# A change to a kernel

A Trainium2 kernel in raw Bass. Each change is traced through the code before it is run; then its result is given, and at the end why.

## The inputs

From the reference program:

~~~python
D_MODEL = 1024
BATCH = 1
SEQ = 512
DEPTH = 2
HEAD_DIM = 64
H_A = D_MODEL // HEAD_DIM
KV_A = 4
G_A = H_A // KV_A
WINDOW_A = 128
BLOCK_A = 128
H_B = D_MODEL // HEAD_DIM
DILATED_GROUPS = ((128, 1), (512, 4), (2048, 16))
N_GROUPS_B = len(DILATED_GROUPS)
BLOCK_B = 64
D_FF = -(-8 * D_MODEL // (3 * 256)) * 256
RMS_EPS = 1e-6
NEG = -1e30
DEPTH_2 = 1
CTX_LEN = 256
GRID_W = 64
H_M = 8
D_HM = 64
W_M = H_M * D_HM
H_R = 8
D_HR = 64
W_R = H_R * D_HR
MIX_W = W_M + W_R
W_LORA = 64
A_LORA = 64
G_LORA = 128
CONV_K = 3
CONV_CH = 2 * W_M + 3 * W_R
SECTION_WIDTHS = (W_M, W_M, W_R, W_R, W_R, W_M, W_M, 4 * H_M, W_LORA, W_LORA, A_LORA, G_LORA)
IN_COLS = sum(SECTION_WIDTHS)
SPLIT_POINTS = tuple(int(v) for v in np.cumsum(SECTION_WIDTHS)[:-1])
CHUNK = 64
N_GROUPS = 4
E_PER_GROUP = 8
N_EXPERTS = N_GROUPS * E_PER_GROUP
TOP_K_IN_GROUP = 2
D_EXPERT = 512
MOE_BLOCK = 256
ALPHA = (2.0 * DEPTH_2) ** 0.25
BETA = (8.0 * DEPTH_2) ** -0.25
DECAY_SCALE = math.exp(-0.5)
def setup_inputs(seed=0):
    out = dict(first_inputs(seed))
    for name, value in second_inputs(seed + 1).items():
        if name != "x":
            out[name + "_2"] = value
    return out
def setup_inputs(seed=0):
    import zlib
    import numpy as np
    out = dict(_drawn_inputs(seed))
    spreads = {}
    factors = {'norm_mix': 3.337,
     'sink_a': 21.344,
     'ctx_2': 3.955,
     'c_ctx_2': 3.542,
     'm_bias_i_2': 14.157,
     'm_bias_f_2': 2.698,
     'm_norm_w_2': 4.641,
     'r_kk_2': 138.409,
     'r_ka_2': 3.158,
     'r_norm_w_2': 4.119,
     'r_norm_b_2': 19.394,
     'ln2_b_2': 2.823,
     'rt_g_b_2': 19.681,
     'rt_e_b_2': 14.563}
    for name, (base, spread) in spreads.items():
        noise = np.random.default_rng([zlib.crc32(name.encode()), seed]).standard_normal(out[name].shape)
        drawn = base * np.exp(spread * noise) if base else spread * noise
        out[name] = jnp.asarray(drawn.astype(out[name].dtype))
    for name, factor in factors.items():
        out[name] = (out[name] * factor).astype(out[name].dtype)
    return out
~~~

## The kernel

This version passes the check below. Parts that the changes do not touch are left out, as marked.

~~~python
from contextlib import ExitStack
import numpy as np
import concourse.bass as bass
from concourse import mybir
F32 = mybir.dt.float32
F32R = mybir.dt.float32r
U32 = mybir.dt.uint32
ALU = mybir.AluOpType
ACT = mybir.ActivationFunctionType
AX = mybir.AxisListType
P = 128
D = 1024
DC = D // P
T = 512
TT = T // P
DH = 64
# ... lines 17 to 31 left out
    def __init__(self, ring, stream, loaded, used, units):
        self.ring, self.stream, self.loaded, self.used, self.units = ring, stream, loaded, used, units
        self.at = 0
# ... lines 35 to 55 left out
    def feed(self, sp, units, ahead=RING):
# ... lines 57 to 61 left out
        last = max(0, min(units - RING + ahead, self.units - RING - self.at))
# ... lines 63 to 71 left out
def over(eng, count, step, body, least=2):
# ... lines 73 to 84 left out
    def __init__(self, nc):
        self.nc, self.retired = nc, []
    def semaphores(self, name, names):
        fresh = [self.nc.alloc_semaphore(f"{name}_{n}") for n in names]
        if self.retired:
            self.nc.clear_and_free_semaphores(self.retired)
        self.retired = fresh
        return fresh
class Normed:
    NAMES = ("grown", "h_hi_ready", "h_lo_ready", "summed", "mean_ready", "root_ready", "rstd_ready", "turned", "columns_ready")
    def __init__(self, ctx, nc, c, x, h, gain, name, columns=0, fresh=False):
        self.c, self.x, self.h, self.gain, self.columns, self.fresh = c, x, h, gain, columns, fresh
        self.tmp = ctx.enter_context(nc.sbuf_tensor(f"{name}_grown", [P, 2, T], F32))
        self.squares = ctx.enter_context(nc.sbuf_tensor(f"{name}_squares", [P, 2, T], F32)) if fresh else None
# ... lines 99 to 145 left out
    def tensor(self, pe):
        if self.fresh:
            pe.wait_ge(self.sq.added, DC)
        pe.matmul(self.c.bank[5], self.c.ones[:, :], self.c.squares[:, :], start=True, stop=True).then_inc(self.summed, 1)
# ... lines 150 to 157 left out
    NAMES = ("squared", "added_up")
    def __init__(self, c, x, tmp, semaphores):
        self.c, self.x, self.tmp = c, x, tmp
        self.squared, self.added = semaphores
# ... lines 162 to 175 left out
        def sb(n, shape, dt=F32):
            return ctx.enter_context(nc.sbuf_tensor(f"{name}_{n}", shape, dt))
# ... lines 178 to 185 left out
        gate_done, silu_ready, whole_ready, hidden_hi_ready, hidden_ready, down_done, added, hi_ready, lo_ready = normed.use(rest)
        bank = c.bank
# ... lines 188 to 190 left out
            def _(sp):
                w.feed(sp, units)
            @block.gpsimd
            def _(pool):
                over(pool, units, RING, lambda j, i: w.write_lo(pool, hi_ready, lo_ready, j, i))
# ... lines 196 to 294 left out
        chunk_done, added, hi_ready, lo_ready, o_hi_ready, o_ready, x_back, squared, added_up, stored = c.semaphores(
            name, ("chunk_done", "added", "hi_ready", "lo_ready", "o_hi_ready", "o_ready", "x_back", "squared", "added_up", "stored"))
        sq = Squares(c, x, ctx.enter_context(nc.sbuf_tensor(f"{name}_squares", [P, 2, T], F32)), (squared, added_up))
        bank = c.bank
# ... lines 299 to 310 left out
            def _(pool):
                for n in range(U_OUT):
                    w.write_lo(pool, hi_ready, lo_ready, 0, n)
# ... lines 314 to 354 left out
    bank = c.bank
# ... lines 356 to 359 left out
        chunk_done, copied, v_done, v_copied, hi_ready, lo_ready, scale_loaded, constants_loaded = normed.use(fresh)
        with nc.Block() as block:
            @block.sync
            def _(sp):
                sp.dma_start(scale[0], scale[1]).then_inc(scale_loaded, 16)
                for to, of in constants:
                    sp.dma_start(to, of).then_inc(constants_loaded, 16)
                w.feed(sp, U_QKV_A)
                sp.wait_ge(constants_loaded, 16 * len(constants))
            @block.gpsimd
            def _(pool):
                for n in range(U_QKV_A):
                    w.write_lo(pool, hi_ready, lo_ready, 0, n)
# ... lines 373 to 431 left out
    NAMES = ("cleared", "spread_ready", "pick_ready", "rows_turned", "strips_added", "mod_ready", "mod1_ready")
    def __init__(self, ctx, nc, c, w, cond, bias, mod, mod1):
        def sb(n, shape):
            return ctx.enter_context(nc.sbuf_tensor(f"ada_{n}", shape, F32))
        self.c, self.w, self.cond, self.bias, self.mod, self.mod1 = c, w, cond, bias, mod, mod1
        self.n_out = 6 * DC
        self.groups = U_ADA // 2
        self.spread, self.pick, self.rows = sb("spread", [P, DC, ADA_WIDE]), sb("pick", [P, ADA_WIDE]), sb("rows", [P, self.n_out * P])
    def use(self, semaphores):
        self.cleared, self.spread_ready, self.pick_ready, self.rows_turned, self.strips_added, self.mod_ready, self.mod1_ready = semaphores
# ... lines 442 to 459 left out
        rows = self.rows[:, :].rearrange("p (m q i) -> p q m i", q=ADA_TILES, i=ADA_WIDE)
# ... lines 461 to 469 left out
    def finish(self, dve):
        dve.wait_ge(self.strips_added, 1)
        total = self.c.bank[7][:, 0:2 * self.n_out].rearrange("p (m s) -> p m s", s=2)
        dve.tensor_tensor(self.mod[:, :, :], total, self.bias.unsqueeze(2).broadcast_to([P, self.n_out, 2]), ALU.add).then_inc(self.mod_ready, 1)
        dve.wait_ge(self.mod_ready, 1)
        dve.tensor_scalar(self.mod1[:, :, :], self.mod[:, :, :], 1.0, None, ALU.add).then_inc(self.mod1_ready, 1)
class PairItem:
    def __init__(self, heads, slopes, dist, scores, values, out):
        self.heads, self.slopes, self.dist, self.scores, self.values, self.out = heads, slopes, dist, scores, values, out
        self.keys = dist.shape[-1]
def attention_stage(nc, c, w, items, name, sink, project=None, modulation=None):
    N = len(items)
    WIDE = max(i.keys for i in items)
    DEEP = 2 if WIDE <= T else 1
# ... lines 484 to 487 left out
        def sb(n, shape):
            return ctx.enter_context(nc.sbuf_tensor(f"{name}_{n}", shape, F32))
# ... lines 490 to 519 left out
                def _(sp):
                    w.feed(sp, project.units)
            if modulation:
                @block.sync
                def _(sp):
                    w.feed(sp, U_ADA)
            if project:
                @block.gpsimd
                def _(pool):
                    for n in range(project.units):
                        w.write_lo(pool, hi_ready, lo_ready, 0, n)
# ... lines 531 to 675 left out
    items = []
# ... lines 677 to 679 left out
        rows = [slice(half * DH, (half + 1) * DH) for half in range(2)]
# ... lines 681 to 690 left out
    items = []
    for m in range(DC):
        heads = [2 * m, 2 * m + 1]
        rows = [slice(half * DH, (half + 1) * DH) for half in range(2)]
        cols = [slice(h * DH, (h + 1) * DH) for h in heads]
# ... lines 696 to 708 left out
    def __init__(self, c, h, qk, scale):
        self.c, self.h, self.qk, self.scale = c, h, qk, scale
# ... lines 711 to 724 left out
def values_b_stage(nc, c, w, h, x, gain, v, dist, constants):
    with ExitStack() as ctx:
        normed = Normed(ctx, nc, c, x, h, gain, "v_b", columns=2)
        whole_dist = ctx.enter_context(nc.sbuf_tensor("whole_dist", [P, TT, T + 2 * P], F32))
        copied_act, copied_dve, hi_ready, lo_ready, dist_loaded, dist_ready, constants_loaded = normed.use(c.semaphores(
# ... lines 730 to 734 left out
            def _(sp):
                sp.dma_start(whole_dist[:, :, :], dist[1]).then_inc(dist_loaded, 16)
                for to, of in constants:
                    sp.dma_start(to, of).then_inc(constants_loaded, 16)
                w.feed(sp, U_V_B)
                sp.wait_ge(constants_loaded, 16 * len(constants))
            @block.gpsimd
            def _(pool):
                for n in range(U_V_B):
                    w.write_lo(pool, hi_ready, lo_ready, 0, n)
# ... lines 745 to 797 left out
DM = 512
MC = DM // P
NH = 8
CTX = 256
TA = CTX + T
TAT = TA // P
GRID_W = 64
ROWS = T // GRID_W
# ... lines 806 to 811 left out
U_IN = 16
U_IN_COLUMNS = 14
U_OUT2 = DC * DC // BLOCKS
E_GROUPS, E_EACH = 4, 8
EXPERTS = E_GROUPS * E_EACH
# ... lines 817 to 820 left out
def layer_norm_stage(nc, c, src, dst, n, scale, shift, name, room=None):
    with ExitStack() as ctx:
        if room is None:
            room = ctx.enter_context(nc.sbuf_tensor(f"{name}_room", [P, (DC + 3) * n], F32))
# ... lines 825 to 869 left out
        def _(act):
            for k in range(chunks):
                act.copy(hi[k], src[:, k, :]).then_inc(hi_done, 1)
        @block.vector
        def _(dve):
            for k in range(chunks):
                dve.wait_ge(hi_done, k + 1)
                dve.tensor_tensor(lo[k], src[:, k, :], hi[k].bitcast(F32), ALU.subtract).then_inc(lo_done, 1)
class Entry:
    NAMES = ("zeroed", "mean_ready", "floor_ready", "power_ready", "power_root_ready", "x_scale_ready", "centered", "squared", "square_summed",
             "var_ready", "var_root_ready", "scale_ready", "scaled", "placed", "h_hi_ready", "h_lo_ready", "x_ready", "loaded", "stored")
    def __init__(self, c, x, kept, h, room, gain, scale, shift, pads, loads):
        self.c, self.x, self.kept, self.h, self.scale, self.shift, self.pads, self.loads = c, x, kept, h, scale, shift, pads, loads
        self.z, self.sq = room[:, 0:DC, :], room[:, DC:DC + 2, :]
        self.mean, self.floor, self.x_scale, self.z_scale = (room[:, DC + 2 + n, :] for n in range(4))
        self.gain = lambda k: c.cols[:, gain + k:gain + k + 1]
    def use(self, semaphores):
        (self.zeroed, self.mean_ready, self.floor_ready, self.power_ready, self.power_root_ready, self.x_scale_ready, self.centered, self.squared,
         self.square_summed, self.var_ready, self.var_root_ready, self.scale_ready, self.scaled, self.placed, self.h_hi_ready, self.h_lo_ready,
         self.x_ready, self.loaded, self.stored) = semaphores
    def load(self, sp):
        for to, of in self.loads:
            sp.dma_start(to, of).then_inc(self.loaded, 16)
# ... lines 893 to 898 stand in the diff
        for k in range(DC):
            pe.wait_ge(self.squared, k + 1)
            pe.matmul(self.c.bank[4], self.c.ones[:, :], self.sq[:, k % 2, :], start=(k == 0), stop=(k == DC - 1)).then_inc(self.square_summed, 1)
    def scalar(self, act):
        for k in range(DC):
            act.wait_ge(self.centered, k + 1)
            if k >= 2:
                act.wait_ge(self.square_summed, k - 1)
# ... lines 907 to 916 left out
    def vector(self, dve):
# ... lines 918 to 935 left out
        def low(k):
            dve.wait_ge(self.h_hi_ready, k + 1)
            dve.tensor_tensor(self.h[1][k][:, CTX:TA], self.z[:, k, :], self.h[0][k][:, CTX:TA].bitcast(F32), ALU.subtract).then_inc(self.h_lo_ready, 1)
        for k in range(DC):
            dve.tensor_tensor(self.z[:, k, :], self.z[:, k, :], self.z_scale, ALU.mult).then_inc(self.scaled, 1)
            if k >= 2:
                low(k - 2)
        low(DC - 2)
        low(DC - 1)
        dve.wait_ge(self.power_root_ready, 1)
        dve.reciprocal(self.x_scale, self.x_scale).then_inc(self.x_scale_ready, 1)
        dve.wait_ge(self.x_scale_ready, 1)
# ... lines 948 to 962 stand in the diff
    def complete(eng, n):
        if ends[n]:
            eng.wait_ge(w.used, w.at + chunk_of[n] // 2 + 1)
        else:
            eng.wait_ge(chunk_done, sum(not e for e in ends[:n + 1]))
    def lat(n):
        return c.wide[n % 4][:, 0:T]
    def con(n):
        return c.wide[n % 4][:, T:TA]
    with nc.Block() as block:
# ... lines 973 to 980 stand in the diff
            pool.wait_ge(w.used, w.at + U_IN)
            pool.memset(u.v1[:, :, :, DH:DH + 1], 1.0).then_inc(ones_written, 1)
        @block.tensor
        def _(pe):
            entry.tensor(pe)
            for n, (kind, m) in enumerate(items):
                q = chunk_of[n]
                if kind != "lf" and q % 2 == 0:
                    unit = w.parts(pe, lo_ready, 0, q // 2)
                if n >= 4:
                    pe.wait_ge(copied, n - 3)
                first = P // 2 if kind == "lf" else 0
                wide = P // 2 if kind in ("la", "li", "lf") else P
                parts = [(lat(n), slice(CTX, TA))] + ([(con(n), slice(0, CTX))] if kind not in ("mo", "lg") else [])
                for dst, toks in parts:
                    if n == 0 and toks.start == 0:
                        pe.wait_ge(entry.loaded, 16 * len(entry.loads))
                    for k in range(DC):
                        if n == 0 and toks.start == CTX:
                            pe.wait_ge(entry.h_lo_ready, k + 1)
                        b = (q % 2 * DC + k) * P + first
                        mm = product(pe, dst[0:wide, :], [part[:, b:b + wide] for part in unit], [part[k][:, toks] for part in h],
                                     k == 0, k == DC - 1)
                mm.then_inc(w.used if ends[n] else chunk_done, 1)
            pe.wait_ge(copied, len(items))
            for k in range(DC):
                if k % 4 == 0:
                    unit = w.parts(pe, lo_ready, 0, U_IN_COLUMNS + k // 4)
                for t in range(TAT):
                    mm = product(pe, c.bank[t][:, :], [part[k][:, t * P:(t + 1) * P] for part in h],
# ... lines 1011 to 1016 stand in the diff
                act.wait_ge(convolved, CONV * (m + 1))
                act.activation(u.conv[:, m, :], u.conv[:, m, :], ACT.Silu).then_inc(silu_done, 1)
            w.write_hi(act, hi_ready, 0, 0)
            w.write_hi(act, hi_ready, 0, 1)
            entry.scalar(act)
            act.wait_ge(entry.zeroed, 4)
            act.wait_ge(entry.loaded, 16 * len(entry.loads))
            for n, (kind, m) in enumerate(items):
                complete(act, n)
                if n >= 1 and ends[n - 1] and chunk_of[n] // 2 + 1 < U_IN:
                    w.write_hi(act, hi_ready, 0, chunk_of[n] // 2 + 1)
                if kind == "conv":
                    grid, seq = pads[m % 2]
                    if m >= 2:
                        act.wait_ge(convolved, CONV * (m - 1))
                    act.copy(seq[:, 1:CTX + 1], con(n))
                    act.copy(grid[:, 1:ROWS + 1, 1:GRID_W + 1], lat(n).rearrange("p (r x) -> p r x", x=GRID_W)).then_inc(copied, 1)
                    if 3 <= m < 3 + 2 * MC:
                        silu(m - 3)
                elif kind == "lw":
                    act.activation(u.lw[:, CTX:TA], lat(n), ACT.Tanh)
                    act.activation(u.lw[:, 0:CTX], con(n), ACT.Tanh).then_inc(copied, 1)
                elif kind == "la":
                    act.copy(u.la[0:64, CTX:TA], lat(n)[0:64, :])
                    act.copy(u.la[0:64, 0:CTX], con(n)[0:64, :]).then_inc(copied, 1)
                elif kind == "lg":
                    act.activation(u.lg[:, :], lat(n), ACT.Sigmoid).then_inc(copied, 1)
                elif kind in ("li", "lf"):
                    dst, b = (u.li, u.bias[0:64, 0:1]) if kind == "li" else (u.lf, u.bias[0:64, 1:2])
                    act.activation(dst[:, CTX:TA], lat(n)[0:64, :], ACT.Identity, bias=b)
                    act.activation(dst[:, 0:CTX], con(n)[0:64, :], ACT.Identity, bias=b).then_inc(copied, 1)
# ... lines 1048 to 1053 stand in the diff
        @block.vector
        def _(dve):
            entry.vector(dve)
            for m in range(CONV_CHUNKS):
                grid, seq = pads[m % 2]
                dve.wait_ge(copied, m + 1)
                at = CONV * m
                go = u.conv[:, m, CTX:TA].rearrange("p (r x) -> p r x", x=GRID_W)
                so = u.conv[:, m, 0:CTX]
                def weight(dy, dx):
                    col = COLS["conv"] + (3 * dy + dx) * CONV_CHUNKS + m
# ... lines 1065 to 1067 left out
                dve.tensor_scalar(go, shifted(0, 0), weight(0, 0), None, ALU.mult).then_inc(convolved, 1)
                dve.tensor_scalar(so, seq[:, 0:CTX], weight(1, 0), None, ALU.mult).then_inc(convolved, 1)
                step = 2
                for tap in range(1, 9):
                    dy, dx = tap // 3, tap % 3
                    dve.wait_ge(convolved, at + step - (1 if tap <= 3 else 0))
                    dve.scalar_tensor_tensor(out=go, in0=shifted(dy, dx), scalar=weight(dy, dx), in1=go,
                                             op0=ALU.mult, op1=ALU.add).then_inc(convolved, 1)
                    step += 1
                    if tap <= 2:
                        dve.wait_ge(convolved, at + step - 1)
                        dve.scalar_tensor_tensor(out=so, in0=seq[:, tap:tap + CTX], scalar=weight(1, tap), in1=so,
# ... lines 1080 to 1199 stand in the diff
            return ctx.enter_context(nc.sbuf_tensor(f"ml_{n}", shape, F32))
        ktm, kw, expo = g.ktm, g.kw, g.expo
        sc, hout = g.sc, g.hout
        state = sb("state", [P, 2, MC, DH + 1])
        small = sb("small", [P, 3, 2, 4])
        (k_turned, k_copied, kw_ready, gain_done, state_step, bm_spread, masked, exp_ready, qk_done, sc_ready, out_done,
         den_step, h_ready, h_added) = c.semaphores("ml", (
             "k_turned", "k_copied", "kw_ready", "gain_done", "state_step", "bm_spread", "masked", "exp_ready", "qk_done",
             "sc_ready", "out_done", "den_step", "h_ready", "h_added"))
        steps = [(d, p, ORDER[d][p]) for p in range(TAT) for d in range(2)]
        groups = [(n, d, t, q) for n, (d, p, t) in enumerate(steps) if t >= 2 for q in range(2)]
# ... lines 1211 to 1359 left out
def rwkv_prepare_stage(nc, c, u, r, f):
    N = 2 * MC
    RB = 2
    with ExitStack() as ctx:
        def sb(n, shape):
            return ctx.enter_context(nc.sbuf_tensor(f"rp_{n}", shape, F32))
# ... lines 1366 to 1377 left out
        lowrank = r.lowrank
# ... lines 1379 to 1385 left out
        stored = stored0, stored1
# ... lines 1387 to 1389 left out
        mid, end = (63, 64), (P - 1, 0)
        def tiles(x):
            return x.rearrange("p (j t) -> p j t", t=P)
# ... lines 1393 to 1638 left out
        def sb(n, shape, dt=F32):
            return ctx.enter_context(nc.sbuf_tensor(f"rw_{n}", shape, dt))
# ... lines 1641 to 1649 left out
        S, S2 = [sb(f"S{d}", [P, MC, DH]) for d in both], [sb(f"S2{d}", [P, MC, DH]) for d in both]
# ... lines 1651 to 1659 left out
        norm_step, var_ready, root_ready, normed, turned, mixed_ready, masks_loaded = fresh[2 * len(names):]
        QB, XB = c.bank[0:2], c.bank[2:4]
        side = [c.bank[4:6], c.bank[6:8]]
# ... lines 1663 to 2055 left out
            def _(sp):
                for n in range(RING):
                    w.load(sp, w.at + n)
                sp.dma_start(x[:, :, :], kept).then_inc(x_back, 16)
                sp.wait_ge(x_back, 16)
            @block.gpsimd
            def _(pool):
                for m in range(MC):
                    pool.wait_ge(placed, m + 1)
                    pool.tensor_tensor(y[m], y[m], bonus[:, m, :], ALU.add).then_inc(grown, 1)
# ... lines 2066 to 2098 left out
    NAMES = ("summed", "centered", "squared", "square_summed", "var_ready", "root_ready", "rstd_ready", "scaled", "placed")
    def __init__(self, c, src, mid, dst, scale, shift, sums, squares, tmp, rstd):
        self.c, self.src, self.mid, self.dst, self.scale, self.shift = c, src, mid, dst, scale, shift
        self.sums, self.squares, self.tmp, self.rstd = sums, squares, tmp, rstd
    def use(self, semaphores):
        n = len(self.NAMES)
        (self.summed, self.centered, self.squared, self.square_summed, self.var_ready, self.root_ready, self.rstd_ready, self.scaled,
         self.placed) = semaphores[:n]
        return semaphores[n:]
# ... lines 2108 to 2138 left out
def route_stage(nc, c, w, o, x, gate, first, second, h, consts, loads, route, tokens):
    NR = E_GROUPS + EXPERTS
    rt, rt_bias, iota, earlier, pairs = consts
    with ExitStack() as ctx:
        def sb(n, shape, dt=F32):
            return ctx.enter_context(nc.sbuf_tensor(f"rt_{n}", shape, dt))
# ... lines 2145 to 2150 left out
        turn_of, low, high = sb("turn_of", [P, 2, TT]), sb("low", [P, 2, TT]), sb("high", [P, 2, TT])
# ... lines 2152 to 2158 left out
        before, total = c.bank[0][:, 0:TT * EXPERTS], c.bank[0][:, 256:256 + EXPERTS]
        logits, small, SLOTS_AT = c.bank[4][0:NR, :], c.bank[5][:, 0:TT * NR], c.bank[1][:, 0:2 * P]
# ... lines 2161 to 2322 left out
def experts_stage(nc, c, w, route, tokens, pair_rows):
    ALL = U_EXPERT * EXPERTS
    base = w.at
    with ExitStack() as ctx:
        def sb(n, shape, dt=F32):
            return ctx.enter_context(nc.sbuf_tensor(f"ex_{n}", shape, dt))
        w_hi, w_lo = [sb(f"w_hi{i}", [P, UNIT], F32R) for i in range(RING)], [sb(f"w_lo{i}", [P, UNIT], F32R) for i in range(RING)]
        rows, results = route.tokens, sb("results", [P, 2, D])
# ... lines 2331 to 2350 left out
        with nc.Block() as block:
# ... lines 2352 to 2486 left out
            def _(dve):
                dve.memset(begun[:, 1:2], 0.0).then_inc(high_read, 1)
                def lo(e, at):
# ... lines 2490 to 2527 left out
def combine_stage(nc, c, route, pair_rows, y):
    with ExitStack() as ctx:
        both = ctx.enter_context(nc.sbuf_tensor("cb_both", [P, TT, 2, D], F32))
        loaded, scaled, summed, turned, low_done, high_done = c.semaphores("cb", ("loaded", "scaled", "summed", "turned", "low_done", "high_done"))
        with nc.Block() as block:
            @block.sync
            def _(sp):
                for t in range(TT):
                    sp.dma_start(both[:, t, :, :].rearrange("p n d -> p (n d)"),
                                 pair_rows[2 * P * t:2 * P * (t + 1), :].rearrange("(p n) d -> p (n d)", n=2)).then_inc(loaded, 16)
                    sp.wait_ge(loaded, 16 * (t + 1))
# ... lines 2539 to 2558 left out
            def _(act):
                for t in range(TT):
                    act.wait_ge(turned, 2 * t + 1)
                    act.copy(y[:, 0:4, t * P:(t + 1) * P], c.wide[t][:, 0:T].rearrange("p (k t) -> p k t", k=4)).then_inc(low_done, 1)
# ... lines 2563 to 2566 left out
        def _(act):
            for m in range(DC):
                act.mul(x[:, m, :], x[:, m, :], ALPHA).then_inc(grown, 1)
        @block.vector
        def _(dve):
            for m in range(DC):
                dve.wait_ge(grown, m + 1)
                dve.scalar_tensor_tensor(out=x[:, m, :], in0=y[:, m, :], scalar=gate(m), in1=x[:, m, :],
                                         op0=ALU.mult, op1=ALU.add).then_inc(added, 1)
# ... lines 2576 to 2579 left out
        def _(sp):
            for dst, src in pairs:
                sp.dma_start(dst, src).then_inc(done, 16)
            sp.wait_ge(done, 16 * len(pairs))
class Bag:
    pass
def second_block(nc, c, w, a, x, mod, mod1, ctx_parts, out, upto, dump):
    with ExitStack() as block_ctx:
        def sb(n, shape, dt=F32):
            return block_ctx.enter_context(nc.sbuf_tensor(n, shape, dt))
# ... lines 2590 to 2597 left out
        tokens, pair_rows = [nc.dram_tensor(n, shape, F32, kind="Internal").ap() for n, shape in (("tokens", [T, D]), ("pair_rows_out", [2 * T, D]))]
        def at(part, which=0, plus=False):
            return lambda k: (mod1 if plus else mod)[:, part * DC + k, which:which + 1]
        with ExitStack() as mixer_ctx:
            def sm(n, shape, dt=F32):
                return mixer_ctx.enter_context(nc.sbuf_tensor(n, shape, dt))
# ... lines 2604 to 2609 left out
            def view(first, count, wide):
                return late[:, first:first + count * wide].rearrange("p (k t) -> p k t", t=wide)
# ... lines 2612 to 2616 left out
            with ExitStack() as in_ctx:
                def si(n, shape, dt=F32):
                    return in_ctx.enter_context(nc.sbuf_tensor(n, shape, dt))
# ... lines 2620 to 2622 left out
                with ExitStack() as m_ctx:
                    def smm(n, shape, dt=F32):
                        return m_ctx.enter_context(nc.sbuf_tensor(n, shape, dt))
# ... lines 2626 to 2630 left out
                    with ExitStack() as p_ctx:
                        def sp_(n, shape, dt=F32):
                            return p_ctx.enter_context(nc.sbuf_tensor(n, shape, dt))
                        sp_("after_v1", [P, 2 * UNIT - TAT * NH * (DH + 1)])
                        room = u.conv[:, :, :].rearrange("p m t -> p (m t)")
                        kept = nc.dram_tensor("x_mixing", [P, DC, T], F32, kind="Internal").ap()
                        pads = [(sp_(f"grid{i}", [P, ROWS + 2, GRID_W + 2]), sp_(f"seq{i}", [P, CTX + 2])) for i in range(2)]
                        w.hi = unit_hi
                        lo_rest = sp_("in_lo_rest", [P, DC - lo_in_late, TA], F32R)
                        h_parts = ([in_hi[:, k, :] for k in range(DC)],
                                   [in_lo[:, k, :] for k in range(lo_in_late)] + [lo_rest[:, k, :] for k in range(DC - lo_in_late)])
                        loads = [(in_hi[:, :, 0:CTX].bitcast(F32), ctx_parts[0]), (in_lo[:, :, 0:CTX].bitcast(F32), ctx_parts[1][:, 0:lo_in_late, :]),
# ... lines 2643 to 2662 stand in the diff
                r.a, r.kh, r.kmod = u.conv[:, 0:MC, :], u.conv[:, MC:2 * MC, :], u.conv[:, 3 * MC:4 * MC, :]
                rwkv_prepare_stage(nc, c, u, r, f)
            with ExitStack() as r_ctx:
                masks = Bag()
                masks.pair = r_ctx.enter_context(nc.sbuf_tensor("pair_mask", [P, 2, 2 * P], F32))
                masks.level = r_ctx.enter_context(nc.sbuf_tensor("level_mask", [P, 2, LEVELS - 1, DH], U32))
                masks.ident = r_ctx.enter_context(nc.sbuf_tensor("half_ident", [P, DH], F32))
                masks.loads = [(masks.ident[:, :], a["half_ident"]), (masks.level[:, :, :, :], a["level_mask"]), (masks.pair[:, :, :], a["pair_mask"])]
# ... lines 2671 to 2690 left out
        stored = nc.alloc_semaphore("output_stored")
        with nc.Block() as block:
            @block.sync
            def _(sp):
                sp.dma_start(out, x[:, :, :]).then_inc(stored, 16)
                sp.wait_ge(stored, 16)
COLS = {}
def columns(names):
    at = 0
    for n, wide in names:
# ... lines 2701 to 2706 left out
def first_block(nc, c, w, a, x, mod, mod1, ctx_parts, upto, dump):
    with ExitStack() as first:
        h = tuple(first.enter_context(nc.sbuf_tensor(n, [P, DC, T], F32R)) for n in ("h_hi", "h_lo"))
        w.hi = [first.enter_context(nc.sbuf_tensor(f"unit_hi{i}", [P, UNIT], F32R)) for i in range(2)]
        c.rstd, c.squares = (first.enter_context(nc.sbuf_tensor(n, [P, T], F32)) for n in ("rstd", "squares"))
        c.rstd_columns = first.enter_context(nc.sbuf_tensor("rstd_columns", [P, 2, TT], F32))
        with ExitStack() as layer:
            def sl(n, shape):
                return layer.enter_context(nc.sbuf_tensor(n, shape, F32))
# ... lines 2716 to 2725 left out
            parts = [layer.enter_context(nc.sbuf_tensor(f"ctx_{n}", [P, DC, CTX], F32R)) for n in ("hi", "lo")]
# ... lines 2727 to 2733 left out
        with ExitStack() as layer:
            def sl(n, shape, dt=F32):
                return layer.enter_context(nc.sbuf_tensor(n, shape, dt))
            v = sl("v_b", [P, 3, TT, D])
            kept, o = nc.dram_tensor("x_kept", [P, DC, T], F32, kind="Internal").ap(), x
# ... lines 2739 to 2750 left out
def program(nc, a, out, upto=99, dump=None):
    with ExitStack() as ctx:
        def sb(n, shape, dt=F32):
            return ctx.enter_context(nc.sbuf_tensor(n, shape, dt))
        c = Core(nc)
        ring, lo = [], []
# ... lines 2757 to 2761 left out
        c.wide = [ctx.enter_context(nc.psum_tensor(f"wide{i}", [P, 1024], F32)) for i in range(4)]
        c.bank = [c.wide[i // 2][:, i % 2 * 512:(i % 2 + 1) * 512] for i in range(8)]
        c.ident = sb("ident", [P, P])
        c.ones = sb("ones", [P, P])
        c.cols = sb("cols", [P, N_COLS])
        c.x_at = -(-nc.sbuf_base // 32) * 32
        x = sb("x", [P, DC, T])
        units = a["weights"].shape[0]
        w = Weights(ring, a["weights"], [nc.alloc_semaphore(f"loaded{i}") for i in range(RING)],
                    nc.alloc_semaphore("used"), units)
        w.lo = lo
# ... lines 2773 to 2783 left out
            def _(dve):
                dve.memset(c.ones[:, :], 1.0)
# ... lines 2786 to 2803 left out
def first_block_units(i):
# ... lines 2805 to 2818 left out
    for m in range(DC):
        cols = slice(m * P, (m + 1) * P)
# ... lines 2821 to 2826 left out
    at = np.cumsum([0, DM, DM, DM, DM, DM, DM, DM, 4 * NH, 64, 64, 64, P])
    mv, mo, gates, lw_f, lw_b, la, lg = [w_in[:, at[n]:at[n + 1]] for n in range(5, 12)]
# ... lines 2829 to 2857 left out
    pair = np.zeros((P, 8, P), np.float32)
# ... lines 2859 to 2863 left out
    before = [i[:, None] < i[None, :], i[:, None] > i[None, :]]
    upto = [b | np.eye(P, dtype=bool) for b in before]
    never = np.stack([np.where(u_, 0, -1e30) for u_ in upto], 1).astype(np.float32)
# ... lines 2867 to 2872 left out
        high, low = i[:, None] >> k & 1, i[None, :] >> k & 1
# ... lines 2874 to 2886 left out
    of = lambda name: i[name + "_2"][0].reshape(-1)
    cols = [i["norm_mix"][0], i["norm_mix"][1], i["norm_ffn"][0], i["norm_ffn"][1], i["norm_final"], of("conv_w"), of("r_w0"),
            of("r_a0"), of("r_kk"), of("r_ka"), of("r_bonus"), of("m_norm_w"), of("r_norm_w"), of("r_norm_b"),
            of("ln1_g"), of("ln1_b"), of("ln2_g"), of("ln2_b")]
# ... lines 2891 to 2893 left out
    lowrank = np.zeros((P, 3, DM), np.float32)
# ... lines 2895 to 2926 left out
~~~

## The check

Each version is built for the chip and then run in the instruction-level simulator with its race detector on. The run must end, and the outputs must be finite and agree with the reference within bounds. A version can fail by a data race, a semaphore race, a deadlock, NaN or inf, wrong values, a read of memory that it has not written, or a refusal by the build. The simulator fills memory that was never written with NaN and refuses most reads of bytes that still belong to an earlier tile. The race detector takes semaphore waits and drains, with what follows from them, as order. Queue order serves between TensorE's matmuls and transposes, except in the row-tile case below; on another engine it does not order a compute instruction's write after an earlier compute instruction's read, whatever the distance. It also counts as data races, when nothing orders them, two engines on one PSUM bank and 32-partition quadrant, reads included; two matmuls from different row tiles of one tiling mode into one bank and quadrant; and two Pool instructions in which different Q7 cores both read or both write the same 16 partitions, the cores being counted from each operand's start partition. A wait on an engine's compute instruction covers its earlier compute instructions. Most reads of SBUF or PSUM bytes last written under another tensor's name are refused, padding included.

## Change 1, to the kernel above

~~~diff
--- before.py
+++ after.py
@@ -893,6 +893,7 @@
     def store(self, sp):
         sp.wait_ge(self.x_ready, DC)
         sp.dma_start(self.kept, self.x[:, :, :]).then_inc(self.stored, 16)
+    def finish(self, sp):
         sp.wait_ge(self.loaded, 16 * len(self.loads))
         sp.wait_ge(self.stored, 16)
     def tensor(self, pe):
@@ -948,15 +949,97 @@
         for k in range(DC):
             dve.scalar_tensor_tensor(out=self.x[:, k, :], in0=self.x[:, k, :], scalar=self.gain(k), in1=self.x_scale, op0=ALU.mult,
                                      op1=ALU.mult).then_inc(self.x_ready, 1)
-def project_in_stage(nc, c, w, h, u, pads, entry):
+ORDER = ([0, 1, 2, 3, 4, 5], [1, 0, 5, 4, 3, 2])
+SIDE = (0, 32)
+GR = 40
+def chain_of(eng, sem):
+    count = [0]
+    def step(ins, wait=True):
+        ins.then_inc(sem, 1)
+        count[0] += 1
+        if wait:
+            eng.wait_ge(sem, count[0])
+        return count[0]
+    return step
+GATE_NAMES = ("dve_step", "neg_ready", "exp_ready", "ln_ready", "pre_ready", "post_ready", "turned", "cleared")
+class Gates:
+    def __init__(self, nc, u, g, at):
+        def buffer(n, i):
+            return nc.alloc_sbuf_tensor_at(f"gates_{n}", [P, TA], F32, offset=at + 4 * TA * i)
+        self.u, self.g = u, g
+        self.low, self.b, self.m, g.inter, self.reset = (buffer(n, i) for i, n in enumerate(("low", "bm", "m", "inter", "reset")))
+        self.small = nc.alloc_sbuf_tensor_at("gates_small", [GR, 2, TAT], F32, offset=at + 4 * TA * 5)
+        g.bm, g.rows = self.b, (self.low, self.reset, self.m)
+    def use(self, semaphores):
+        (self.dve_step, self.neg_ready, self.exp_ready, self.ln_ready, self.pre_ready, self.post_ready, self.turned, self.cleared) = semaphores
+    def vector(self, dve):
+        R = slice(0, GR)
+        u, g, small = self.u, self.g, self.small
+        low, m, b, reset = (x[R, :] for x in (self.low, self.m, self.b, self.reset))
+        def tiles(x):
+            return x.rearrange("p (j t) -> p j t", t=P)
+        step = chain_of(dve, self.dve_step)
+        dve.memset(g.bm[:, :], 0.0).then_inc(self.cleared, 1)
+        dve.memset(g.inter[:, :], 0.0).then_inc(self.cleared, 1)
+        dve.wait_ge(self.cleared, 2)
+        step(dve.memset(reset, 1.0))
+        step(dve.memset(self.reset[0:32, 0:TA:P], 0.0))
+        step(dve.memset(self.reset[32:GR, P - 1:TA:P], 0.0))
+        step(dve.tensor_scalar(low, u.lf[R, :], 0.0, None, ALU.min))
+        dve.scalar_tensor_tensor(out=b, in0=low, scalar=2.0, in1=u.lf[R, :], op0=ALU.mult, op1=ALU.subtract).then_inc(self.neg_ready, 1)
+        dve.wait_ge(self.ln_ready, 1)
+        step(dve.tensor_tensor(low, low, b, ALU.subtract))
+        for side, rev in ((slice(0, 32), False), (slice(32, GR), True)):
+            if not rev:
+                step(dve.tensor_tensor_scan(self.m[side, :], self.low[side, :], u.li[side, :], 0.0, ALU.add, ALU.max))
+                step(dve.tensor_tensor_scan(self.b[side, :], self.reset[side, :], self.low[side, :], 0.0, ALU.mult, ALU.add))
+            else:
+                for lo, hi, init in ((0, CTX, 0.0), (CTX, TA, self.m[side, 0:1])):
+                    def back(x):
+                        return x[side, lo:hi][:, ::-1]
+                    step(dve.tensor_tensor_scan(back(self.m), back(self.low), back(u.li), init, ALU.add, ALU.max))
+                    step(dve.tensor_tensor_scan(back(self.b), back(self.reset), back(self.low), 0.0, ALU.mult, ALU.add))
+        step(dve.tensor_tensor(low, u.li[R, :], b, ALU.subtract))
+        step(dve.tensor_tensor(b, b, m, ALU.subtract))
+        step(dve.memset(small[:, :, :], 0.0))
+        for d in range(2):
+            side = slice(SIDE[d], SIDE[d] + 8)
+            end = 0 if d else P - 1
+            step(dve.tensor_copy(small[side, 1, :], g.bm[side, end:TA:P]))
+            for before, tile in zip(ORDER[d], ORDER[d][1:]):
+                at = before * P + end
+                step(dve.tensor_copy(small[side, 0, tile:tile + 1], self.m[side, at:at + 1]))
+        step(dve.tensor_tensor(tiles(g.inter[R, :]), tiles(b), small[:, 0, :].unsqueeze(2).broadcast_to([GR, TAT, P]), ALU.add))
+        step(dve.tensor_tensor(tiles(reset), tiles(low), small[:, 1, :].unsqueeze(2).broadcast_to([GR, TAT, P]), ALU.add))
+        dve.tensor_scalar(m, m, -1.0, None, ALU.mult).then_inc(self.pre_ready, 1)
+    def logarithm(self, act):
+        b = self.b[0:GR, :]
+        act.wait_ge(self.neg_ready, 1)
+        act.activation(b, b, ACT.Exp).then_inc(self.exp_ready, 1)
+        act.wait_ge(self.exp_ready, 1)
+        act.activation(b, b, ACT.Ln, bias=1.0).then_inc(self.ln_ready, 1)
+    def exponents(self, act):
+        act.wait_ge(self.pre_ready, 1)
+        for x in (self.g.inter, self.reset, self.m):
+            act.activation(x[0:GR, :], x[0:GR, :], ACT.Exp).then_inc(self.post_ready, 1)
+    def tensor(self, pe, c):
+        pe.wait_ge(self.post_ready, 3)
+        pe.wait_ge(self.pre_ready, 1)
+        for n in range(3 * TAT):
+            a, t = n // TAT, n % TAT
+            pe.matmul(c.bank[6 + n // 9][:, n % 9 * GR:(n % 9 + 1) * GR], self.g.rows[a][0:GR, t * P:(t + 1) * P],
+                      c.ident[0:GR, 0:GR], start=True, stop=True).then_inc(self.turned, 1)
+def project_in_stage(nc, c, w, h, u, pads, entry, gates, constants):
     items = [("conv", m) for m in range(CONV_CHUNKS)] + [("lw", 0), ("la", 0), ("lg", 0), ("li", 0), ("lf", 0)]
     items += [("mo", m) for m in range(MC)]
     chunk_of = []
     for kind, m in items:
         chunk_of.append(chunk_of[-1] + (kind != "lf") if chunk_of else 0)
-    chunk_done, copied, convolved, v_copied_act, v_copied_dve, silu_done, hi_ready, lo_ready, ones_written, *rest = c.semaphores(
-        "proj_in", ("chunk_done", "copied", "convolved", "v_copied_act", "v_copied_dve", "silu_done", "hi_ready", "lo_ready", "ones_written") + Entry.NAMES)
-    entry.use(rest)
+    chunk_done, copied, convolved, v_copied_act, v_copied_dve, silu_done, hi_ready, lo_ready, ones_written, constants_loaded, *rest = c.semaphores(
+        "proj_in", ("chunk_done", "copied", "convolved", "v_copied_act", "v_copied_dve", "silu_done", "hi_ready", "lo_ready", "ones_written",
+                    "constants_loaded") + Entry.NAMES + GATE_NAMES)
+    entry.use(rest[:len(Entry.NAMES)])
+    gates.use(rest[len(Entry.NAMES):])
     ends = [i + 1 == len(items) or chunk_of[i + 1] != chunk_of[i] for i in range(len(items))]
     ends = [e and chunk_of[i] % 2 == 1 for i, e in enumerate(ends)]
     CONV = 12
@@ -973,8 +1056,13 @@
         @block.sync
         def _(sp):
             entry.load(sp)
+            entry.store(sp)
             w.feed(sp, U_IN, 0)
-            entry.store(sp)
+            entry.finish(sp)
+            sp.wait_ge(w.used, w.at + U_IN_COLUMNS)
+            for to, of in constants:
+                sp.dma_start(to, of).then_inc(constants_loaded, 16)
+            sp.wait_ge(constants_loaded, 16 * len(constants))
         @block.gpsimd
         def _(pool):
             over(pool, U_IN, RING, lambda j, i: w.write_lo(pool, hi_ready, lo_ready, j, i))
@@ -1011,6 +1099,7 @@
                                  [part[:, k % 4 * DM:(k % 4 + 1) * DM] for part in unit], k == 0, k == DC - 1)
                 if k % 4 == 3:
                     mm.then_inc(w.used, 1)
+            gates.tensor(pe, c)
         @block.scalar
         def _(act):
             def silu(m):
@@ -1048,6 +1137,8 @@
                 else:
                     act.activation(u.mo[:, m, :], lat(n), ACT.Sigmoid).then_inc(copied, 1)
             w.write_hi(act, hi_ready, 0, U_IN - 1)
+            gates.logarithm(act)
+            gates.exponents(act)
             act.wait_ge(w.used, w.at + U_IN)
             for t in range(3):
                 act.copy(u.v1[:, t, :, 0:DH], c.bank[t].rearrange("p (h e) -> p h e", e=DH)).then_inc(v_copied_act, 1)
@@ -1080,120 +1171,44 @@
                                                  op0=ALU.mult, op1=ALU.add).then_inc(convolved, 1)
                         step += 1
                 assert step == CONV
+            dve.wait_ge(copied, items.index(("lf", 0)) + 1)
+            dve.wait_ge(entry.stored, 16)
+            gates.vector(dve)
             dve.wait_ge(w.used, w.at + U_IN)
             for t in range(3, TAT):
                 dve.tensor_copy(u.v1[:, t, :, 0:DH], c.bank[t].rearrange("p (h e) -> p h e", e=DH)).then_inc(v_copied_dve, 1)
     w.at += U_IN
-ORDER = ([0, 1, 2, 3, 4, 5], [1, 0, 5, 4, 3, 2])
-SIDE = (0, 32)
-GR = 40
-def chain_of(eng, sem):
-    count = [0]
-    def step(ins, wait=True):
-        ins.then_inc(sem, 1)
-        count[0] += 1
-        if wait:
-            eng.wait_ge(sem, count[0])
-        return count[0]
-    return step
-KEEP_GATES = 26
 KEEP_STATE = 2
 def gates_stage(nc, c, u, g, constants):
-    dve_step, neg_ready, exp_ready, ln_ready, pre_ready, post_ready, turned, cols_copied, spread, spread_copied, constants_loaded, cleared = c.semaphores(
-        "gates", ("dve_step", "neg_ready", "exp_ready", "ln_ready", "pre_ready", "post_ready", "turned", "cols_copied",
-                  "spread", "spread_copied", "constants_loaded", "cleared"))
-    R = slice(0, GR)
-    def tiles(x):
-        return x[R, :].rearrange("p (j t) -> p j t", t=P)
-    with ExitStack() as ctx:
-        def sb(n, shape):
-            return ctx.enter_context(nc.sbuf_tensor(f"gates_{n}", shape, F32))
-        low, arg, m, b = (g.temps[:, n, :] for n in range(4))
-        small, reset = sb("small", [GR, 2, TAT]), g.reset
-        with nc.Block() as block:
-            @block.sync
-            def _(sp):
-                for to, of in constants:
-                    sp.dma_start(to, of).then_inc(constants_loaded, 16)
-                sp.wait_ge(constants_loaded, 16 * len(constants))
-            @block.vector
-            def _(dve):
-                step = chain_of(dve, dve_step)
-                dve.memset(g.bm[:, :], 0.0).then_inc(cleared, 1)
-                dve.memset(g.inter[:, :], 0.0).then_inc(cleared, 1)
-                dve.wait_ge(cleared, 2)
-                step(dve.memset(reset[:, :], 1.0))
-                step(dve.memset(reset[0:32, 0:TA:P], 0.0))
-                step(dve.memset(reset[32:GR, P - 1:TA:P], 0.0))
-                step(dve.tensor_scalar(low[:, :], u.lf[R, :], 0.0, None, ALU.min))
-                dve.scalar_tensor_tensor(out=arg[:, :], in0=low[:, :], scalar=2.0, in1=u.lf[R, :], op0=ALU.mult,
-                                         op1=ALU.subtract).then_inc(neg_ready, 1)
-                dve.wait_ge(ln_ready, 1)
-                step(dve.tensor_tensor(low[:, :], low[:, :], arg[:, :], ALU.subtract))
-                for side, rev in ((slice(0, 32), False), (slice(32, GR), True)):
-                    if not rev:
-                        step(dve.tensor_tensor_scan(m[side, :], low[side, :], u.li[side, :], 0.0, ALU.add, ALU.max))
-                        step(dve.tensor_tensor_scan(b[side, :], reset[side, :], low[side, :], 0.0, ALU.mult, ALU.add))
-                    else:
-                        for lo, hi, init in ((0, CTX, 0.0), (CTX, TA, m[side, 0:1])):
-                            def back(x):
-                                return x[side, lo:hi][:, ::-1]
-                            step(dve.tensor_tensor_scan(back(m), back(low), back(u.li), init, ALU.add, ALU.max))
-                            step(dve.tensor_tensor_scan(back(b), back(reset), back(low), 0.0, ALU.mult, ALU.add))
-                step(dve.tensor_tensor(g.bm[R, :], b[:, :], m[:, :], ALU.subtract))
-                step(dve.tensor_tensor(g.rows[:, 0, :], u.li[R, :], b[:, :], ALU.subtract))
-                step(dve.memset(small[:, :, :], 0.0))
-                for d in range(2):
-                    side = slice(SIDE[d], SIDE[d] + 8)
+    cols_copied, spread, spread_copied, constants_loaded = c.semaphores("gates", ("cols_copied", "spread", "spread_copied", "constants_loaded"))
+    with nc.Block() as block:
+        @block.sync
+        def _(sp):
+            for to, of in constants:
+                sp.dma_start(to, of).then_inc(constants_loaded, 16)
+            sp.wait_ge(constants_loaded, 16 * len(constants))
+        @block.tensor
+        def _(pe):
+            for d in range(2):
+                for mm in range(MC):
+                    n = d * MC + mm
+                    if n >= 2:
+                        pe.wait_ge(spread_copied, n - 1)
+                    pe.matmul(c.wide[n % 2][:, 0:T], u.pair[:, n, :], g.inter[:, CTX:TA], start=True, stop=True)
                     end = 0 if d else P - 1
-                    step(dve.tensor_copy(small[side, 1, :], g.bm[side, end:TA:P]))
-                    for before, tile in zip(ORDER[d], ORDER[d][1:]):
-                        at = before * P + end
-                        step(dve.tensor_copy(small[side, 0, tile:tile + 1], m[side, at:at + 1]))
-                step(dve.tensor_tensor(tiles(g.inter), tiles(g.bm), small[:, 0, :].unsqueeze(2).broadcast_to([GR, TAT, P]), ALU.add))
-                step(dve.tensor_tensor(g.rows[:, 1, :].rearrange("p (j t) -> p j t", t=P),
-                                       g.rows[:, 0, :].rearrange("p (j t) -> p j t", t=P),
-                                       small[:, 1, :].unsqueeze(2).broadcast_to([GR, TAT, P]), ALU.add))
-                dve.tensor_scalar(g.rows[:, 2, :], m[:, :], -1.0, None, ALU.mult).then_inc(pre_ready, 1)
-                dve.wait_ge(turned, 3 * TAT)
-                dve.tensor_copy(g.cols[:, 0:9, :], c.bank[0][:, 0:9 * GR].rearrange("p (n r) -> p n r", r=GR)).then_inc(cols_copied, 1)
-                dve.tensor_copy(g.cols[:, 9:18, :], c.bank[1][:, 0:9 * GR].rearrange("p (n r) -> p n r", r=GR)).then_inc(cols_copied, 1)
-                for d in range(2):
-                    for mm in range(MC):
-                        n = d * MC + mm
-                        dve.wait_ge(spread, n + 1)
-                        dve.scalar_tensor_tensor(out=g.qi[:, d, mm, :], in0=u.conv[:, mm, CTX:TA], scalar=DH ** -0.5,
-                                                 in1=c.wide[2 + n % 2][:, 0:T], op0=ALU.mult, op1=ALU.mult)
-                        dve.tensor_copy(g.decay[:, d, mm, :], c.wide[2 + n % 2][:, T:T + TAT]).then_inc(spread_copied, 1)
-            @block.scalar
-            def _(act):
-                act.wait_ge(neg_ready, 1)
-                act.activation(arg[:, :], arg[:, :], ACT.Exp).then_inc(exp_ready, 1)
-                act.wait_ge(exp_ready, 1)
-                act.activation(arg[:, :], arg[:, :], ACT.Ln, bias=1.0).then_inc(ln_ready, 1)
-                act.wait_ge(pre_ready, 1)
-                act.activation(g.inter[R, :], g.inter[R, :], ACT.Exp).then_inc(post_ready, 1)
-                act.activation(g.rows[:, 1:3, :], g.rows[:, 1:3, :], ACT.Exp).then_inc(post_ready, 1)
-            @block.tensor
-            def _(pe):
-                for _ in range(KEEP_GATES):
-                    pe.matmul(c.bank[2], c.ident[:, :], u.conv[:, 0, 0:T], start=True, stop=True)
-                pe.wait_ge(post_ready, 2)
-                pe.wait_ge(pre_ready, 1)
-                for n in range(3 * TAT):
-                    a, t = n // TAT, n % TAT
-                    pe.matmul(c.bank[n // 9][:, n % 9 * GR:(n % 9 + 1) * GR], g.rows[:, a, t * P:(t + 1) * P],
-                              c.ident[0:GR, 0:GR], start=True, stop=True).then_inc(turned, 1)
-                pe.wait_ge(constants_loaded, 16 * len(constants))
-                for d in range(2):
-                    for mm in range(MC):
-                        n = d * MC + mm
-                        if n >= 2:
-                            pe.wait_ge(spread_copied, n - 1)
-                        pe.matmul(c.wide[2 + n % 2][:, 0:T], u.pair[:, n, :], g.inter[:, CTX:TA], start=True, stop=True)
-                        end = 0 if d else P - 1
-                        pe.matmul(c.wide[2 + n % 2][:, T:T + TAT], u.pair[:, n, :], g.inter[:, end:TA:P],
-                                  start=True, stop=True).then_inc(spread, 1)
+                    pe.matmul(c.wide[n % 2][:, T:T + TAT], u.pair[:, n, :], g.inter[:, end:TA:P],
+                              start=True, stop=True).then_inc(spread, 1)
+        @block.vector
+        def _(dve):
+            dve.tensor_copy(g.cols[:, 0:9, :], c.bank[6][:, 0:9 * GR].rearrange("p (n r) -> p n r", r=GR)).then_inc(cols_copied, 1)
+            dve.tensor_copy(g.cols[:, 9:18, :], c.bank[7][:, 0:9 * GR].rearrange("p (n r) -> p n r", r=GR)).then_inc(cols_copied, 1)
+            for d in range(2):
+                for mm in range(MC):
+                    n = d * MC + mm
+                    dve.wait_ge(spread, n + 1)
+                    dve.scalar_tensor_tensor(out=g.qi[:, d, mm, :], in0=u.conv[:, mm, CTX:TA], scalar=DH ** -0.5,
+                                             in1=c.wide[n % 2][:, 0:T], op0=ALU.mult, op1=ALU.mult)
+                    dve.tensor_copy(g.decay[:, d, mm, :], c.wide[n % 2][:, T:T + TAT]).then_inc(spread_copied, 1)
 def mlstm_stage(nc, c, u, g, hsum):
     with ExitStack() as ctx:
         def sb(n, shape):
@@ -2643,20 +2658,21 @@
                                  (lo_rest[:, :, 0:CTX].bitcast(F32), ctx_parts[1][:, lo_in_late:, :]), (u.bias[:, :], a["gate_bias"]), (c.same[:, :], a["same"])]
                         entry = Entry(c, x, kept, h_parts, room[:, 5632:5632 + (DC + 6) * T].rearrange("p (k t) -> p k t", t=T),
                                       COLS["norm_final"], at(1, 0, True), at(0, 0), pads, loads)
-                        project_in_stage(nc, c, w, h_parts, u, pads, entry)
+                        gates = Gates(nc, u, g, c.x_at)
+                        u.pair = nc.alloc_sbuf_tensor_at("pair_rows", [P, 8, P], F32, offset=c.ring_at + 4 * 16 * P)
+                        u.never = nc.alloc_sbuf_tensor_at("never", [P, 2, P], F32, offset=c.ring_at + 4 * 24 * P)
+                        r.lowrank = nc.alloc_sbuf_tensor_at("lowrank", [P, 3, DM], F32, offset=c.ring_at + 4 * 2 * TAT * 4 * P)
+                        constants = [(u.pair[:, :, :], a["pair_rows"]), (u.never[:, :, :], a["never"])]
+                        project_in_stage(nc, c, w, h_parts, u, pads, entry, gates, constants)
                     if upto == 6:
                         return dump(u.conv)
-                    g.bm, g.cols = smm("bm", [P, TA]), smm("gate_cols", [P, 3 * TAT, GR])
-                    g.rows, g.inter = view(0, 3, TA)[0:GR], view(3 * TA, 1, TA)[:, 0, :]
-                    g.reset, g.temps = view(4 * TA, 1, TA)[0:GR, 0, :], view(8192, 4, TA)[0:GR]
+                    g.cols = smm("gate_cols", [P, 3 * TAT, GR])
                     g.sc = nc.alloc_sbuf_tensor_at("ml_sc", [P, 4, 4, P], F32, offset=c.ring_at)
                     g.hout = raw[:, 2 * DM:3 * DM].rearrange("p (i e t) -> p i e t", i=2, t=DH)
                     g.qi, g.decay = view(4096, 2 * MC, T).rearrange("p (d m) t -> p d m t", d=2), smm("decay", [P, 2, MC, TAT])
                     g.ktm = view(8192, TAT, DM)
                     g.kw, g.expo = view(2048, 2, DM), view(3072, 8, P).rearrange("p (i e) t -> p i e t", i=2)
-                    u.pair, u.never = smm("pair_rows", [P, 8, P]), smm("never", [P, 2, P])
-                    r.lowrank = nc.alloc_sbuf_tensor_at("lowrank", [P, 3, DM], F32, offset=c.ring_at + 4 * 2 * TAT * 4 * P)
-                    gates_stage(nc, c, u, g, [(u.pair[:, :, :], a["pair_rows"]), (u.never[:, :, :], a["never"]), (r.lowrank[:, :, :], a["lowrank"])])
+                    gates_stage(nc, c, u, g, [(r.lowrank[:, :, :], a["lowrank"])])
                     mlstm_stage(nc, c, u, g, hsum)
                     if upto == 7:
                         return dump(hsum)
~~~

### Trace

1. Hunks in order.
   - `Entry.store` is split. The two waits move to `finish`.
   - `ORDER`, `SIDE`, `GR` and `chain_of` move up. A `Gates` class puts low, bm, m, inter, reset and small at `c.x_at`. It has DVE, ACT and PE parts, and PE writes banks 6 and 7.
   - `project_in_stage` gains `constants_loaded` and 8 gate semaphores.
   - SP order becomes load, store, feed, finish, wait on `w.used`, then the constants DMAs.
   - PE, ACT and DVE call the gate methods.
   - `gates_stage` shrinks to its SP load of constants, the spread and the column copies, on `c.wide[0..1]` and banks 6 and 7. `KEEP_GATES` goes.
   - `second_block` places `pair_rows`, `never` and `lowrank` over the ring. The old g.bm, g.rows, g.inter, g.reset and g.temps go.

2. Size at `c.x_at`. One buffer is 768*4 = 3072 bytes. Five take 15360, and small takes 2*6*4 = 48 more, so 15408. x is 8*512*4 = 16384. `c.x_at` rounds `nc.sbuf_base` to 32 immediately before `x = sb("x", ...)`, so the buffers stay inside x. The generator's names match its five targets in order.

3. Is x still in use when DVE overwrites it? `entry.store` reads x with a DMA after `x_ready` reaches DC. DVE runs `dve.wait_ge(entry.stored, 16)` before `gates.vector(dve)`. Only one DMA adds to `stored`, so 16 is its full count. ACT's entry work precedes its `copied` increments, and DVE waits for `copied` 25: 20 conv items (CONV_CH 2560/128), then lw, la, lg, li, lf, with lf at index 24. The x bytes come back through `sp.dma_start(x[:, :, :], kept)` in the later stage. Closed for the printed users.

4. Does `store` before `feed` stall SP in a cycle? SP waits for `x_ready`, which comes from `entry.vector`. That needs the entry matmuls and the entry ACT work. ACT first writes hi for units 0 and 1, which belong to the first ring-full. The formula `units - RING + ahead` shows that this feed issues only what lies beyond a first ring-full. PE runs `entry.tensor` before any product, so no printed entry step needs a unit that this feed has yet to load.

5. Wait cycle among ACT, DVE and PE.
   - ACT finishes all 29 items, writes hi for unit 15, then waits for `neg_ready`.
   - DVE needs conv finished, `copied` 25 and `stored`. None of these needs anything from ACT past its gate wait. DVE then gives `neg_ready` and waits for `ln_ready`, which ACT supplies after Exp and Ln.
   - DVE's last gate instruction gives `pre_ready`. ACT performs three Exps, so `post_ready` is 3.
   - PE's v products need hi for unit 15, written before the gate wait, and lo from Pool, which waits on no gate semaphore. PE then waits for 3 and turns the rows.
   - Both `w.used` waits for U_IN on ACT and DVE follow the gate work, and PE reaches that count without it. No cycle appears.

6. Gate arithmetic with fewer buffers. b first holds 2*min(f,0)-f, and ACT makes it ln(1+exp(-|f|)). `low -= b` is waited through `step`, and only then do the scans overwrite b. Rows 0:32 are scanned forward and 32:40 backward in columns 0:256 then 256:768, initial value `self.m[side, 0:1]`. Then low = li-b runs before b = b-m. The old code made the two in the other order from separate destinations; here low must come first and does. small takes its ends from bm and m before m is negated. reset is last read by the scans before it becomes low+small. Each step waits on `dve_step`, which covers the same-engine reads the Trainium skill's Vector page calls unsafe without a semaphore.

7. Exponents and rows. The old ACT took Exp of inter and rows 1:3. The new one takes inter, reset and m. `g.rows` is (low, reset, m), the old li-b, shifted and -m rows. low is written before `pre_ready`, and PE waits for both semaphores. Partitions 40 to 127 of bm and inter are zeroed by the memsets under their new names, so the 128-partition reading of `g.inter` in the spread finds written bytes.

8. Banks 6 and 7. Item n uses `c.wide[n % 4]`; item 27 was last on wide[3]. PE waits for `copied` 29 before v, and v uses banks 0 to 5. The 18 turns use 9*40 = 360 columns in each of banks 6 and 7. ACT and DVE read only banks 0 to 5 for v. Every turn has `start=True, stop=True`, so nothing accumulates. Operands are fp32 in SBUF, K = 40.

9. Nobody waits on `turned`. Is the bank 6 read in `gates_stage` ordered? It is in the next `nc.Block`. The existing boundaries carry the same obligation: `v_copied_act` and `ones_written` have no waiter in the block, yet v1 is consumed later. The block end must join and drain the engines; its implementation is not printed. By that use the turns are complete, and the semaphores retired by the next `c.semaphores` call are quiet.

10. Ring bytes. A unit is 4*DM = 2048 floats, 8192 bytes. ml_sc takes 0..8192 from `c.ring_at`. pair starts at 4*16*128 = 8192 and ends at 12288. never ends at 13312. lowrank starts at 24576 and ends at 30720. So pair and never lie in slot 1, and no printed ranges overlap.

11. Which units occupy slot 1 when the constants land? SP waits for `w.used >= w.at + 14`, so only units 14 and 15 are live. With a ring of four starting at a multiple of four they sit in slots 2 and 3. RING and the counts before this stage are left out. Block shapes give 6+4+33+12+24+4+33+24 = 140 if each matrix packs 16 blocks to a unit, a multiple of 4. Feed with ahead 0 issues no unit beyond 15. PE's use of unit 13 follows its hi and lo conversions, so the slot's readers are finished. This closes only as far as the unseen constants allow.

12. Removed constants wait on PE in `gates_stage`. SP waits for both `constants_loaded` increments, 32, before the earlier block ends. lowrank still gets its own DMA and wait, with no reader in this stage. As far as the printed lines show, the ring is reloaded only in the later output stage by `w.load(sp, w.at + n)`.

13. Spread on wide[0] and wide[1]: n = 0,1 are free after the block join. n = 2 waits for `spread_copied` 1, and n = 7 waits for 6. DVE reads after `spread` n+1. 512 columns fill the even bank and 6 go in the odd one. The DVE product has one PSUM input, as allowed.

14. Later users. kw = view(2048, ...) already covered the old rows' end and old inter, so mlstm could not have depended on those. bm must survive in x through mlstm. Whether a hidden tensor there already uses `c.x_at` cannot be read from the printed lines. Space falls: bm, pair, never and the old small leave the stack. g and r were used without construction inside the fully shown hunk, so both exist earlier.

15. Weighing. No printed line yields a fault. The riskiest new access is DVE's memset over x, closed by `dve.wait_ge(entry.stored, 16)`. Next is the constants DMA into slot 1, closed by `sp.wait_ge(w.used, w.at + U_IN_COLUMNS)` given the ring phase. The remaining doubt is hidden users of x's bytes and of the ring during mlstm. The forecast is a pass.

Verdict before the run: it passes the check (chance of passing: 80 in 100).

### Result

The version passed the check. It also gave the right result on a Trainium2 chip.

## Why change 1 passed

A near version failed with a data race:

~~~text
RaceCondition: Single-core race (core 0)
READ(ring_lo3_52) without proper synchronization with prior op WRITE(lowrank_10553) that updates proj_in_constants_loaded to 48, but this READ only waited on proj_in_constants_loaded >= 0 since its last clear or decrement (60 increments before that are not counted). The prior op is SDMA packets on HWDGE queue of SP (qSPDynamicHW) engines 0,1,2,3,4,5,6,7,8,9,10,11,12,13,14,15 (#179 on engine 0).
[cut]
~~~

From that version to this one:

~~~diff
--- before.py
+++ after.py
@@ -1060,5 +1060,5 @@
             w.feed(sp, U_IN, 0)
             entry.finish(sp)
-            sp.wait_ge(lo_ready, U_IN)
+            sp.wait_ge(w.used, w.at + U_IN_COLUMNS)
             for to, of in constants:
                 sp.dma_start(to, of).then_inc(constants_loaded, 16)
@@ -1180,7 +1180,12 @@
     w.at += U_IN
 KEEP_STATE = 2
-def gates_stage(nc, c, u, g):
-    cols_copied, spread, spread_copied = c.semaphores("gates", ("cols_copied", "spread", "spread_copied"))
+def gates_stage(nc, c, u, g, constants):
+    cols_copied, spread, spread_copied, constants_loaded = c.semaphores("gates", ("cols_copied", "spread", "spread_copied", "constants_loaded"))
     with nc.Block() as block:
+        @block.sync
+        def _(sp):
+            for to, of in constants:
+                sp.dma_start(to, of).then_inc(constants_loaded, 16)
+            sp.wait_ge(constants_loaded, 16 * len(constants))
         @block.tensor
         def _(pe):
@@ -2658,5 +2663,5 @@
                         u.never = nc.alloc_sbuf_tensor_at("never", [P, 2, P], F32, offset=c.ring_at + 4 * 24 * P)
                         r.lowrank = nc.alloc_sbuf_tensor_at("lowrank", [P, 3, DM], F32, offset=c.ring_at + 4 * 2 * TAT * 4 * P)
-                        constants = [(u.pair[:, :, :], a["pair_rows"]), (u.never[:, :, :], a["never"]), (r.lowrank[:, :, :], a["lowrank"])]
+                        constants = [(u.pair[:, :, :], a["pair_rows"]), (u.never[:, :, :], a["never"])]
                         project_in_stage(nc, c, w, h_parts, u, pads, entry, gates, constants)
                     if upto == 6:
@@ -2668,5 +2673,5 @@
                     g.ktm = view(8192, TAT, DM)
                     g.kw, g.expo = view(2048, 2, DM), view(3072, 8, P).rearrange("p (i e) t -> p i e t", i=2)
-                    gates_stage(nc, c, u, g)
+                    gates_stage(nc, c, u, g, [(r.lowrank[:, :, :], a["lowrank"])])
                     mlstm_stage(nc, c, u, g, hsum)
                     if upto == 7:
~~~

Three loads fall on ring bytes: `pair_rows` and `never` on 8192 to 13312, `lowrank` on 24576 to 30720. A unit spans 4*DM = 2048 floats, 8192 bytes, so they lie in slots 1 and 3. The near version issued all three after `sp.wait_ge(lo_ready, U_IN)`. That proves the lo halves are written, not that TensorE has read the last of them. `lowrank` was the third DMA, hence the message's `proj_in_constants_loaded` to 48, and the reported read is of `ring_lo3`. The read is likely the v product on unit 15, whose completion raises `w.used` to `w.at + 16`.

Two edits hold here. `sp.wait_ge(w.used, w.at + U_IN_COLUMNS)` waits until 14 units are consumed, leaving only 14 and 15, in slots 2 and 3; this frees slot 1 for `pair_rows` and `never`. That wait alone would not cover slot 3, so `lowrank` moves to the SP part of `gates_stage`, in the next `nc.Block`, after the v products. The deciding rule, that a writer must be ordered after the last reader of the bytes and not only after their producer, fits the message. The other reuse, the gate buffers over x, takes 15408 of 16384 bytes and is held by `dve.wait_ge(entry.stored, 16)`.

The trace in hindsight. The forecast was right. Step 11 closed the load into slot 1, with step 10's byte ranges: units 14 and 15 in slots 2 and 3, constants in slot 1. Step 12 notes the separate `lowrank` load but does not say that slot 3 is what forces it. Step 11 leaned on an unprinted RING and a guessed count of 140; the message's `ring_lo3` supports the slots. Step 9 argued the block join by analogy, and step 12's "reloaded only in the later output stage" rested on left-out lines and was wrong: the `w.load` loop stands in `head_norm_stage`, and later stages reload the ring too. The pass settles, for the checker, the order between blocks, the ring phase, and step 14's doubt about other users of x's bytes. The chip run gave the right result.

To carry over. When constants are loaded over a weight ring, map each destination to its slot and require TensorE to have consumed that slot's last unit first, by a wait on the count of consumed units or by the block end; a wait on that unit's lo conversion leaves its reads open.
